# A change to a kernel

A Trainium2 kernel in raw Bass. Each change is traced through the code before it is run; then its result is given, and at the end why.

## The inputs

From the reference program:

~~~python
D_MODEL = 1024
BATCH = 1
SEQ = 256
DEPTH = 1
DEC_BATCH = 1
DEC_SEQ = 64
PAST_LEN = 512
CHUNK = 64
N_META = 16
Q_BLOCK = 128
M_HEADS = 4
M_DK = D_MODEL // M_HEADS
M_DV = D_MODEL // M_HEADS
M_QK = M_HEADS * M_DK
M_V = M_HEADS * M_DV
CONV_W = 4
A_HEADS = 8
NOPE_DIM = 128
ROPE_DIM = 64
V_HEAD = 128
Q_LORA = 3 * D_MODEL // 8
KV_LORA = D_MODEL // 4
ROPE_THETA = 10000.0
ATTN_SCALE = (NOPE_DIM + ROPE_DIM) ** -0.5
N_EXPERTS = 32
TOP_K = 4
D_FF = D_MODEL
SWIGLU_LIMIT = 7.0
SWIGLU_ALPHA = 1.702
MOE_BLOCK = 128
EPS = 1e-6
IN_SIZES = (2 * M_QK, M_V, M_V, M_HEADS, M_HEADS, Q_LORA, KV_LORA, ROPE_DIM, D_MODEL, D_MODEL)
IN_SPLITS = tuple(int(s) for s in np.cumsum(IN_SIZES)[:-1])
D_IN = int(sum(IN_SIZES))
kernel_name = 'hybrid_mlstm_mla_moe_stream_step'
~~~

The reference program's inputs, by name, type and shape:

~~~text
x_prompt: float32 [1, 256, 1024]
x_sample: float32 [1, 64, 1024]
cache_kv_latent: float32 [1, 1, 512, 256]
cache_k_rope: float32 [1, 1, 512, 64]
state_mlstm_C: float32 [1, 1, 4, 256, 256]
state_mlstm_n: float32 [1, 1, 4, 256]
state_mlstm_m: float32 [1, 1, 4]
state_conv: float32 [1, 1, 3, 2048]
meta_tokens: float32 [16, 1024]
g_mix_norm: float32 [1, 1024]
w_in: float32 [1, 1024, 6856]
b_if: float32 [1, 8]
w_conv: float32 [1, 4, 2048]
b_conv: float32 [1, 2048]
g_mh_norm: float32 [1, 1024]
w_proj_a: float32 [1, 1024, 1024]
g_q_norm: float32 [1, 384]
g_kv_norm: float32 [1, 256]
w_uq: float32 [1, 384, 1536]
w_uk: float32 [1, 256, 8, 128]
w_uv: float32 [1, 256, 8, 128]
w_proj_b: float32 [1, 1024, 1024]
w_out: float32 [1, 1024, 1024]
g_ffn_norm: float32 [1, 1024]
w_router: float32 [1, 1024, 32]
b_router: float32 [1, 32]
w_gate_up: float32 [1, 32, 1024, 2048]
b_gate_up: float32 [1, 32, 2048]
w_down: float32 [1, 32, 1024, 1024]
b_down: float32 [1, 32, 1024]
g_final_norm: float32 [1024]
~~~

## The kernel

This version passes the check below. Parts that the changes do not touch are left out, as marked.

~~~python
import concourse.bass as bass
import numpy as np
from concourse import mybir
from contextlib import ExitStack
F32 = mybir.dt.float32
I32 = mybir.dt.int32
U32 = mybir.dt.uint32
ALU = mybir.AluOpType
ACT = mybir.ActivationFunctionType
AX = mybir.AxisListType
D = 1024
KD = D // 128
TS, TM, TX = 64, 16, 256
TP = TM + TX
NT = TS + TP
PAST = 512
ROWS = [(0, 128), (128, 128), (256, NT - 256)]
CHUNKS = [(0, 64), (64, 16)] + [(80 + 64 * c, 64) for c in range(4)]
KEYS = [(64, 128), (192, 128), (320, 16), (0, 64)]
MH, AH = 4, 8
NOPE, ROPE, KVL, QL = 128, 64, 256, 384
NE, TOPK, BLK = 32, 4, 64
MAXB = NE + NT * TOPK // BLK
NB1 = MAXB + 2
SCALE = float(np.float32((NOPE + ROPE) ** -0.5))
EPS = 1e-6
LIMIT, ALPHA = 7.0, 1.702
NEG = -1e30
CONST_AT = {}
# ... lines 30 to 34 left out
CONST_N = _at
def constants():
    c = np.zeros((128, CONST_N), np.float32)
    def put(name, a):
        o, n = CONST_AT[name]
        c[:a.shape[0], o:o + n] = a
    put("ident", np.eye(128))
    put("ones", np.ones((128, 128)))
    put("below", np.triu(np.ones((128, 128)), 1))
    half = ROPE // 2
    pos = np.concatenate([TM + PAST + np.arange(TS), np.arange(TP)]).astype(np.float32)
    freq = np.float32(10000.0) ** (-np.arange(half, dtype=np.float32) / np.float32(half))
    ang = (pos[None, :] * freq[:, None].astype(np.float32)).astype(np.float32)
    put("cos", np.concatenate([np.cos(ang), np.cos(ang)]))
    put("sin", np.concatenate([-np.sin(ang), np.sin(ang)]))
    put("swap", np.roll(np.eye(ROPE), half, axis=0))
    mask = np.zeros((64, NT))
    for c0, n in CHUNKS:
# ... lines 53 to 58 left out
    put("expert", np.tile(np.arange(NE), (128, 1)))
    put("block", np.tile(np.arange(NB1), (128, 1)))
    put("lane", np.arange(128)[:, None] - 32 * np.arange(4)[None, :])
    return c
PANELS = (["ifq", "kv"] + [f"qk{i}" for i in range(4)] + ["v0", "v1", "o0", "o1", "uq0", "uq1", "ukuv"]
          + [f"g{i}" for i in range(4)] + ["pa0", "pa1", "pb0", "pb1", "wo0", "wo1"])
SLOT = 4096
UPSLOT, DNSLOT = [4, 5, 3, 0], [1, 2]
def by_chunk(pair, h, src):
    return [(pair[:, TS * h:TS * h + TS], src[:, 0:TS]),
            (pair[:, 2 * TS + TM * h:2 * TS + TM * h + TM], src[:, TS:TS + TM]),
            (pair[:, 2 * (TS + TM):2 * NT].rearrange("p (c h t) -> p c h t", c=4, h=2)[:, :, h, :],
             src[:, TS + TM:NT].rearrange("p (c t) -> p c t", c=4))]
def units(hp):
    return [(hp, c) for c in range(6)]
def job_list():
# ... lines 75 to 94 left out
    for hp in range(4):
# ... lines 96 to 100 left out
        for n in range(len(u) + 2):
            if n < len(u):
                j += [("sc",) + u[n] + (p,) for p in range(2 if u[n][1] == 0 else 1)]
            if n >= 2:
                j += [("ol",) + u[n - 2]]
            if 1 <= n <= len(u):
                j += [("pT",) + u[n - 1] + (p,) for p in range(2 if u[n - 1][1] == 0 else 1)]
        j += [("ov", hp, h) for h in (0, 1)]
    j += [("g", i) for i in range(16)]
# ... lines 110 to 115 left out
JOBS = job_list()
JOB = {name: n for n, name in enumerate(JOBS)}
assert len(JOB) == len(JOBS)
def qcol(col):
    return col if col < TS else col + 3
def build(nc, i, o, x_rows_dram, y_rows_dram):
    with ExitStack() as ctx:
        def sb(name, shape, dt=F32):
            return ctx.enter_context(nc.sbuf_tensor(name, shape, dt))
        def sem(name):
            return ctx.enter_context(nc.semaphore(name))
# ... lines 127 to 152 left out
        def cst(name, rows=128):
            at, n = CONST_AT[name]
            return const[0:rows, at:at + n]
        def r3(ap, a):
            return ap.rearrange("p (a b) -> p a b", a=a)
# ... lines 158 to 176 left out
        R_IG, R_LF, R_B, R_A, R_MX, R_WI, R_DN, R_WK = (rows4[:, n, :] for n in range(8))
# ... lines 178 to 184 left out
        C = r3(r_c[:, 0:2056], 8)
# ... lines 186 to 208 left out
        def small(n, rows=128):
            a = tab_at[0]
            tab_at[0] += n
            assert tab_at[0] <= 16 * (NT + 3)
            return r_qk[0:rows, a:a + n]
# ... lines 214 to 229 left out
        be = small(NB1)
        bei = small(NB1)
        nbi = small(2)
        firsti = small(NE)
        pick = r3(small(4 * BLK), 4)
        xg = r3(r_kv[:, 0:512], 8)
        hidT = r3(r_kv[:, 512:1024], 4)
        gt = r_kv[:, 1024:1536]
        up = r_kv[:, 2048:2560]
        sg = r_o[:, 0:512]
        gateT = r_o[0:NE, 1024:1024 + NT]
        hid = r_v[:, 0:512]
        xrow = r_v[0:BLK, 1216:2240]
        yrow = r_xt[:, 1280:1792]
        def up_w(k):
            at = UPSLOT[k // 2] * SLOT + 2 * D * (k % 2)
            return ring[:, at:at + 2 * D]
        def dn_w(j):
            at = DNSLOT[j // 2] * SLOT + 2 * D * (j % 2)
            return ring[:, at:at + 2 * D].rearrange("p (h f) -> p h f", h=2)
        V_GMIX, V_BCONV, V_WCONV, V_GMH, V_GQ, V_GKV, V_N0 = 0, 8, 24, 88, 96, 99, 101
        NVEC = 109
        banks = [ctx.enter_context(nc.psum_tensor(f"bank{b}", [128, 512], F32)) for b in range(8)]
        bank_full = [sem(f"bank_full{b}") for b in range(8)]
        bank_free = [sem(f"bank_free{b}") for b in range(8)]
        def bank(name):
            return banks[JOB[name] % 8]
        def filled(eng, *name):
            n = JOB[name]
            eng.wait_ge(bank_full[n % 8], n // 8 + 1)
        def taken(eng, *name):
            n = JOB[name]
            eng.wait_ge(bank_free[n % 8], n // 8 + 1)
# ... lines 263 to 265 left out
        slot_in = [sem(f"slot_in{n}") for n in range(4)]
        up_in = [sem(f"up_in{n}") for n in range(8)]
        dn_in = [sem(f"dn_in{n}") for n in range(4)]
        (rms_v, rms_s, xn_ready, cq_ready, kv_ready, kr_ready, low_v, low_s, conv_done, sig_ready, qk_ready,
         tail_done, pad_set, ones_set, n_set, lg_d, lg_a, gates_x, gates4, wprev_ready, e_ready, q_scaled, hs_v, hs_s,
# ... lines 271 to 276 left out
        m_glu, gates_set = sem("m_glu"), sem("gates_set")
        (m_xrow, m_gath, m_xg, m_gt, m_sig, m_hid, m_yrow, m_gate, m_up, m_down, m_store, m_dve, m_pick, m_turn, m_hidT,
         fin_v, fin_ss, fin_s, fin_out, all_out) = map(sem, (
             "m_xrow", "m_gath", "m_xg", "m_gt", "m_sig", "m_hid", "m_yrow", "m_gate", "m_up", "m_down", "m_store",
             "m_dve", "m_pick", "m_turn", "m_hidT", "fin_v", "fin_ss", "fin_s", "fin_out", "all_out"))
        m_rows_in, m_read = sem("m_rows_in"), sem("m_read")
        desti_set, blocks_out, x_sent = sem("desti_set"), sem("blocks_out"), sem("x_sent")
        yrow_free, zero_set, rows_zeroed = sem("yrow_free"), sem("zero_set"), sem("rows_zeroed")
        fin_y = [sem(f"fin_y{t}") for t in range(3)]
        dve_step, act_step = sem("dve_step"), sem("act_step")
        def pslot(p, n):
            return ring[:, (p % 4) * SLOT:(p % 4) * SLOT + n]
# ... lines 289 to 300 left out
        for p, name in enumerate(PANELS):
# ... lines 302 to 309 left out
            elif name[:2] == "uq":
                PV[name] = r3(pslot(p, 3 * 768), 3)
                c = int(name[2])
                loads[name] = [(PV[name], i["w_uq"][0].rearrange("(k p) c -> p k c", p=128)[
                    :, :, 768 * c:768 * c + 768])]
            else:
                v = pslot(p, 4096)
                PV["uk"], PV["uv"] = r3(v[:, 0:2048], 2), r3(v[:, 2048:4096], 2)
# ... lines 318 to 331 left out
        def panel_here(eng, name):
            eng.wait_ge(slot_in[PANELS.index(name) % 4], need[name])
# ... lines 334 to 337 left out
        def _(sp):
# ... lines 339 to 359 left out
            sp.dma_start(b_if[:, :], i["b_if"].rearrange("a (j h) -> h (a j)", h=4),
                         allow_slow_non_contiguous=True).then_inc(ld_mem, 16)
            sp.dma_start(mst[:, 0:1], i["state_mlstm_m"].rearrange("a b h -> h (a b)"),
                         allow_slow_non_contiguous=True).then_inc(ld_mem, 16)
            sp.dma_start(C[:, :, 0:256], i["state_mlstm_C"][0, 0].rearrange("h (b p) e -> p (h b) e", p=128)
                         ).then_inc(ld_mem, 16)
# ... lines 366 to 382 left out
            sp.dma_start(x1[0:80, 2, :], i["x_prompt"][0, 176:256, :]).then_inc(ld_x1, 16)
            sp.dma_start(up_w(0), gu[:, 0, 0, :]).then_inc(up_in[0], 16)
            sp.dma_start(up_w(1), gu[:, 0, 1, :]).then_inc(up_in[1], 16)
            sp.dma_start(up_w(2), gu[:, 0, 2, :]).then_inc(up_in[2], 16)
            sp.dma_start(up_w(3), gu[:, 0, 3, :]).then_inc(up_in[3], 16)
            filled(sp, "yb", 7)
            sp.dma_start(g_ffn_b, i["g_ffn_norm"].broadcast_to([128, D])).then_inc(ld_late, 16)
            sp.dma_start(up_w(4), gu[:, 0, 4, :]).then_inc(up_in[4], 16)
            sp.dma_start(up_w(5), gu[:, 0, 5, :]).then_inc(up_in[5], 16)
            sp.dma_start(up_w(6), gu[:, 0, 6, :]).then_inc(up_in[6], 16)
            sp.dma_start(up_w(7), gu[:, 0, 7, :]).then_inc(up_in[7], 16)
            sp.wait_ge(stored, 16 * 14)
            sp.dma_start(bd_rows, i["b_down"][0]).then_inc(ld_late, 16)
# ... lines 396 to 400 left out
            for j in range(4):
                sp.dma_start(dn_w(j), dn[:, 0, :, j, :]).then_inc(dn_in[j], 16)
            sp.wait_ge(moe_tab, 1)
            with sp.Fori(1, NE) as e:
                before = sp.value_load(firsti[0:1, bass.ds(e, 1)].bitcast(I32), min_val=0, max_val=MAXB)
                for k in range(8):
                    sp.wait_ge(m_up, before * 7 + min(k, 6) + 1)
                    sp.dma_start(up_w(k), gu[:, bass.ds(e, 1), k, :].rearrange("p a f -> p (a f)")
                                 ).then_inc(up_in[k], 16)
                for j in range(4):
                    sp.wait_ge(m_down, before * 4 + j + 1)
                    sp.dma_start(dn_w(j), dn[:, bass.ds(e, 1), :, j, :].rearrange("p a h f -> p (a h) f")
                                 ).then_inc(dn_in[j], 16)
        @block.tensor
        def _(pe):
            def begin(*name):
                n = JOB[name]
                if n >= 8:
                    pe.wait_ge(bank_free[n % 8], n // 8)
                return banks[n % 8]
            def end(ins, *name):
                ins.then_inc(bank_full[JOB[name] % 8], 1)
            def group(out, pairs, **kw):
                for n, (l, r) in enumerate(pairs):
                    ins = pe.matmul(out, l, r, start=(n == 0), stop=(n == len(pairs) - 1), **kw)
                return ins
            def turn(out, src):
                return pe.transpose(out, src, ident[0:src.shape[0], 0:src.shape[0]])
            pe.wait_ge(ld_const, 16)
            pe.wait_ge(ld_vec, 192)
            b = begin("vecT")
            end(turn(b[:, 0:NVEC], vec_rows[0:NVEC, :]), "vecT")
            b = begin("convT")
            end(turn(b[:, 0:48], conv_rows[:, :]), "convT")
            for t, (c0, n) in enumerate(ROWS):
                pe.wait_ge(xn_ready, t + 1)
                for s in range(2):
                    b = begin("xT", t, s)
                    for k in range(4):
                        ins = turn(b[:, n * k:n * k + n], xn_rows[0:n, t, 128 * (4 * s + k):128 * (4 * s + k) + 128])
                    end(ins, "xT", t, s)
            def project(name, panel, at, m, src=xT, kk=KD):
                b = begin(*name)
                end(group(b[0:m, 0:NT], [(PV[panel][:, k, at:at + m], src[:, k, :]) for k in range(kk)]), *name)
# ... lines 445 to 463 left out
            for n in range(16):
                if n == 8:
                    pe.wait_ge(kv_ready, 2)
                    pe.wait_ge(kr_ready, 1)
                    for t, (c0, m) in enumerate(KEYS):
                        b = begin("kvrow", t)
                        turn(b[0:m, 0:128], lat[:, 0, c0:c0 + m])
                        turn(b[0:m, 128:256], lat[:, 1, c0:c0 + m])
                        end(turn(b[0:m, 256:320], krT[:, c0:c0 + m]), "kvrow", t)
                panel_here(pe, f"qk{n // 4}")
                project(("qk", n), f"qk{n // 4}", 128 * (n % 4), 128)
# ... lines 475 to 482 left out
            for c, (c0, m) in enumerate(CHUNKS):
                for q, row in enumerate((R_A, R_DN, R_WK)):
                    at = 12 * c + 4 * q
                    ins = turn(b[0:m, at:at + 4], row[:, c0:c0 + m])
            end(ins, "cols")
            for n in range(8):
# ... lines 489 to 491 left out
            b = begin("convrow")
            end(turn(b[0:96, 0:128], tail[:, :, :, :].rearrange("p a b c -> p (a b c)")), "convrow")
            for n in range(8):
                panel_here(pe, f"o{n // 4}")
# ... lines 496 to 499 left out
            def heads_turned(c):
                m = CHUNKS[c][1]
                pe.wait_ge(hn_ready, c + 1)
                b = begin("hT", c)
                for k in range(8):
                    ins = turn(b[:, 64 * k:64 * k + m],
                               num[0:m, c % 2, k // 2, 128 * (k % 2):128 * (k % 2) + 128])
                end(ins, "hT", c)
            for c, (c0, m) in enumerate(CHUNKS):
                q0 = qcol(c0)
                for s in range(2):
                    b = begin("krow", c, s)
                    for k in range(4):
                        ins = turn(b[0:m, 128 * k:128 * k + 128], qk[:, 8 + 4 * s + k, q0:q0 + m])
                    end(ins, "krow", c, s)
                for s in range(2):
                    b = begin("vrow", c, s)
                    for k in range(4):
                        ins = turn(b[0:m, 128 * k:128 * k + 128], vT[:, 4 * s + k, c0:c0 + m])
                    end(ins, "vrow", c, s)
                b = begin("s", c)
# ... lines 521 to 529 left out
                if c == 0:
                    pe.wait_ge(ones_set, 1)
                    pe.wait_ge(ld_mem, 64)
                    pe.wait_ge(n_set, 1)
                else:
                    for n in range(8):
                        taken(pe, "upd", c - 1, n)
# ... lines 537 to 547 left out
                if c in (0, 5):
                    for n in range(8):
                        taken(pe, "upd", c, n)
                    b = begin("nT", c)
                    end(turn(b[0:8, 0:128], C[:, :, 256]), "nT", c)
                if c:
                    heads_turned(c - 1)
            heads_turned(5)
            pe.wait_ge(ld_cache, 32)
            for t in range(4):
                b = begin("cacheT", t)
                turn(b[:, 0:128], cache_row[:, t, 0:128])
                turn(b[:, 128:256], cache_row[:, t, 128:256])
                end(turn(b[0:64, 256:384], cache_row[:, t, 256:320]), "cacheT", t)
            for t in range(4):
                taken(pe, "cacheT", t)
                taken(pe, "kvrow", t)
            panel_here(pe, "ukuv")
            for hp in range(4):
                b = begin("ukT", hp)
                for h in (0, 1):
                    for r in (0, 1):
                        at = 128 * (2 * hp + h)
                        ins = turn(b[:, 256 * h + 128 * r:256 * h + 128 * r + 128], PV["uk"][:, r, at:at + 128])
                end(ins, "ukT", hp)
                w = f"uq{hp // 2}"
# ... lines 574 to 591 left out
                def scores(hp, c):
                    c0, m = CHUNKS[c]
                    ql_ = [qlat[:, r, 2 * c0:2 * c0 + 2 * m] for r in (0, 1)]
                    qr_ = qr[:, 2 * c0:2 * c0 + 2 * m]
                    parts = [(cache_lat, 0, PAST, cache_kr), (lat, 0, TS, krT)] if c == 0 else \
                        [(lat, TS, c0 + m - TS, krT)]
                    for p, (kl, k0, n, kr_) in enumerate(parts):
                        b = begin("sc", hp, c, p)
                        end(group(b[0:2 * m, 0:n], [(ql_[r], kl[:, r, k0:k0 + n]) for r in (0, 1)]
                                  + [(qr_, kr_[:, k0:k0 + n])]), "sc", hp, c, p)
                def key_tiles(c):
                    if c == 0:
                        return [(0, k, 128, cache_row[:, k, :]) for k in range(4)] + [(1, 4, TS, kvrow[:, 3, :])]
                    n = sum(CHUNKS[c]) - TS
                    return [(0, k, min(128, n - 128 * k), kvrow[:, k, :]) for k in range((n + 127) // 128)]
                def turn_probs(hp, c):
                    u, m, sizes = 6 * hp + c, CHUNKS[c][1], key_tiles(c)
                    pr = prob[0:2 * m, u % 2, :]
                    pe.wait_ge(pnorm, u + 1)
                    for p in range(sizes[-1][0] + 1):
                        b = begin("pT", hp, c, p)
                        for pp, k, n, _ in sizes:
                            if pp == p:
                                ins = turn(b[0:n, 128 * (k % 4):128 * (k % 4) + 2 * m], pr[:, 128 * k:128 * k + n])
                        end(ins, "pT", hp, c, p)
                def attend(hp, c):
                    u, m, sizes = 6 * hp + c, CHUNKS[c][1], key_tiles(c)
                    pt = pT[:, u % 2, :, :]
                    for p in range(sizes[-1][0] + 1):
                        taken(pe, "pT", hp, c, p)
                    b = begin("ol", hp, c)
                    for r in (0, 1):
                        ins = group(b[:, 128 * r:128 * r + 2 * m],
                                    [(row[0:n, 128 * r:128 * r + 128], pt[0:n, k, 0:2 * m]) for _, k, n, row in sizes])
                    end(ins, "ol", hp, c)
# ... lines 627 to 642 left out
                project(("g", n), f"g{n // 4}", 128 * (n % 4), 128)
            for c in range(6):
                taken(pe, "hT", c)
            for n in range(8):
                panel_here(pe, f"pa{n // 4}")
                project(("ya", n), f"pa{n // 4}", 128 * (n % 4), 128, oT)
            for hp in range(4):
                for h in (0, 1):
                    taken(pe, "ov", hp, h)
            for n in range(8):
                panel_here(pe, f"pb{n // 4}")
                project(("yb", n), f"pb{n // 4}", 128 * (n % 4), 128, ovT)
            pe.wait_ge(mix_a, 8)
            for t, (c0, m) in enumerate(ROWS):
                for s in range(2):
                    panel_here(pe, f"wo{s}")
                    b = begin("out", t, s)
                    end(group(b[0:m, :], [(mixed[:, k, c0:c0 + m], PV[f"wo{s}"][:, k, :]) for k in range(8)]),
                        "out", t, s)
            for t, (c0, m) in enumerate(ROWS):
                pe.wait_ge(x2_ready, t + 1)
                for s in range(2):
                    b = begin("x2T", t, s)
                    for k in range(4):
                        ins = turn(b[:, m * k:m * k + m], x2[0:m, t, 128 * (4 * s + k):128 * (4 * s + k) + 128])
                    end(ins, "x2T", t, s)
            pe.wait_ge(ld_late, 64)
            for t, (c0, m) in enumerate(ROWS):
                for s in range(2):
                    taken(pe, "x2T", t, s)
                b = begin("lg", t)
                end(group(b[0:m, 0:NE], [(x2T[:, k, c0:c0 + m], w_rt[:, k, :]) for k in range(8)]), "lg", t)
            pe.wait_ge(chosen_set, 3)
            for t, (c0, m) in enumerate(ROWS):
                b = begin("pos", t)
                pairs = [(cst("ones")[0:ROWS[s][1], 0:m], chosen[0:ROWS[s][1], s, :]) for s in range(t)]
                pairs += [(cst("below")[0:m, 0:m], chosen[0:m, t, :])]
                end(group(b[0:m, 0:NE], pairs), "pos", t)
            b = begin("cnt")
            end(group(b[:, 0:NE], [(cst("ones")[0:n, :], chosen[0:n, t, :]) for t, (_, n) in enumerate(ROWS)]), "cnt")
            for t, (c0, m) in enumerate(ROWS):
                pe.wait_ge(gates_set, t + 1)
                b = begin("gT", t)
                end(turn(b[0:NE, 0:m], gmat[0:m, t, :]), "gT", t)
            for t, (c0, m) in enumerate(ROWS):
                taken(pe, "gT", t)
                for s in range(2):
                    b = begin("bd", t, s)
                    end(group(b[0:m, :], [(gateT[:, c0:c0 + m], bd_rows[:, 512 * s:512 * s + 512])]), "bd", t, s)
            xt_bank, ht_bank, gate_bank, up_bank, out_bank = (banks[n] for n in range(5))
            def tokens_turned():
                for k in range(8):
                    ins = turn(xt_bank[:, BLK * k:BLK * k + BLK], xrow[:, 128 * k:128 * k + 128])
                ins.then_inc(m_gath, 1)
            pe.wait_ge(moe_tab, 1)
            taken(pe, "cnt")
            for t in range(3):
                taken(pe, "pos", t)
                for s in range(2):
                    taken(pe, "bd", t, s)
            nb = pe.value_load(nbi[0:1, 0:1].bitcast(I32), min_val=NE, max_val=MAXB)
            pe.wait_ge(m_xrow, 16)
            tokens_turned()
            def half(bank, t):
                return bank[BLK * t:BLK * t + BLK, :]
            def bias(b):
                pe.wait_ge(m_pick, b + 1)
                for q in range(4):
                    pe.matmul(half(gate_bank if q < 2 else up_bank, q % 2), pick[:, q, :], bgu[:, :],
                              start=True, stop=False, skip_group_check=True)
            bias(0)
            with pe.Fori(0, nb) as b:
                e = pe.value_load(bei[0:1, bass.ds(b, 1)].bitcast(I32), min_val=0, max_val=NE - 1)
                pe.wait_ge(m_xg, b + 1)
                for k in range(6):
                    pe.wait_ge(up_in[k], 16 * e + 16)
                    w = up_w(k)
                    for q in range(4):
                        ins = pe.matmul(half(gate_bank if q < 2 else up_bank, q % 2), xg[:, k, :],
                                        w[:, 512 * q:512 * q + 512], start=False, stop=False, skip_group_check=True)
                    ins.then_inc(m_up, 1)
                for k in (6, 7):
                    pe.wait_ge(up_in[k], 16 * e + 16)
                for bank_, q0, done in ((gate_bank, 0, m_gate), (up_bank, 2, m_up)):
                    for k in (6, 7):
                        for t in range(2):
                            ins = pe.matmul(half(bank_, t), xg[:, k, :],
                                            up_w(k)[:, 512 * (q0 + t):512 * (q0 + t) + 512], start=False,
                                            stop=(k == 7), skip_group_check=True)
                    ins.then_inc(done, 1)
                pe.wait_ge(m_xrow, 16 * b + 32)
                pe.sem_inc(m_rows_in, 1)
                tokens_turned()
                pe.wait_ge(m_read, b + 1)
                bias(b + 1)
                pe.wait_ge(m_hid, b + 1)
                for j in range(4):
                    ins = turn(ht_bank[:, 128 * j:128 * j + 128], hid[:, 128 * j:128 * j + 128])
                ins.then_inc(m_turn, 1)
                pe.wait_ge(m_hidT, b + 1)
                pe.wait_ge(yrow_free, b + 1)
                for j in range(4):
                    pe.wait_ge(dn_in[j], 16 * e + 16)
                    w = dn_w(j)
                    for h in range(2):
                        for t in range(2):
                            ins = pe.matmul(half(out_bank, t), hidT[:, j, BLK * h:BLK * h + BLK],
                                            w[:, h, 512 * t:512 * t + 512], start=(j == 0 and h == 0),
                                            stop=(j == 3 and h == 1), skip_group_check=True)
                    ins.then_inc(m_down, 1)
        @block.scalar
        def _(act):
            steps = [0]
            def step(ins):
                steps[0] += 1
                ins.then_inc(act_step, 1)
                act.wait_ge(act_step, steps[0])
            def take(ins, *name):
                n = JOB[name]
                ins.then_inc(bank_free[n % 8], 1)
                act.wait_ge(bank_free[n % 8], n // 8 + 1)
            def signal(ins, s, v):
                ins.then_inc(s, 1)
                act.wait_ge(s, v)
            def copy(out, src, scale=1.0):
                return act.activation(out, src, ACT.Copy, scale=scale)
            act.wait_ge(ld_x, 80)
            for t, (_, n) in enumerate(ROWS):
                signal(act.activation(xn_rows[0:n, t, :], x_rows[0:n, t, :], ACT.Square, accum_out=ss[0:n, t:t + 1]),
                       rms_s, t + 1)
            for t, (_, n) in enumerate(ROWS):
                act.wait_ge(rms_v, t + 1)
                signal(act.activation(ss[0:n, t:t + 1], ss[0:n, t:t + 1], ACT.Sqrt), rms_s, 4 + t)
            filled(act, "vecT")
            take(copy(vec[:, 0:NVEC], bank(("vecT",))[:, 0:NVEC]), "vecT")
            filled(act, "convT")
            take(copy(convst[:, :, :], bank(("convT",))[:, 0:48].rearrange("p (j c) -> p j c", j=3)), "convT")
            for n in range(3):
                filled(act, "cq", n)
                signal(act.activation(sq[:, n, :], bank(("cq", n))[:, 0:NT], ACT.Square), cq_ready, n + 1)
                take(copy(cq[:, n, :], bank(("cq", n))[:, 0:NT], vec[:, V_GQ + n:V_GQ + n + 1]), "cq", n)
            for n in range(2):
                filled(act, "ckv", n)
                signal(act.activation(sq[:, 3 + n, :], bank(("ckv", n))[:, 0:NT], ACT.Square), cq_ready, n + 4)
                take(copy(lat[:, n, :], bank(("ckv", n))[:, 0:NT]), "ckv", n)
            filled(act, "kr")
            take(copy(kr_raw, bank(("kr",))[0:64, 0:NT]), "kr")
            for n, r in enumerate((rq, rk)):
                act.wait_ge(low_v, n + 1)
                signal(act.activation(r, r, ACT.Sqrt), low_s, n + 1)
            act.wait_ge(lg_d, 1)
            signal(act.activation(R_MX, R_A, ACT.Exp), lg_a, 1)
            act.wait_ge(lg_d, 2)
            signal(act.activation(R_MX, R_MX, ACT.Ln), lg_a, 2)
            act.wait_ge(gates_x, 1)
            step(act.activation(R_WI, R_WI, ACT.Exp, scale=-1.0))
            step(act.activation(R_DN, R_DN, ACT.Exp, scale=-1.0))
            signal(act.activation(R_WK, R_WK, ACT.Exp), gates4, 1)
            def sigmoid_qk(n):
                act.wait_ge(conv_done, n + 1)
                if n >= 2:
                    act.wait_ge(qk_ready, n - 1)
                signal(act.activation(sig[:, n % 2, :], qk[:, n, :], ACT.Sigmoid), sig_ready, n + 1)
            act.wait_ge(pad_set, 1)
            for n in range(16):
                if n == 8:
                    for t, (c0, m) in enumerate(KEYS):
                        filled(act, "kvrow", t)
                        take(copy(kvrow[0:m, t, :], bank(("kvrow", t))[0:m, 0:320]), "kvrow", t)
                filled(act, "qk", n)
                if n >= 2:
                    act.wait_ge(conv_done, n - 1)
                    act.wait_ge(tail_done, n - 1)
                p = bank(("qk", n))
                step(copy(u_pad[:, n % 2, 0:3], convst[:, :, n]))
                step(copy(u_pad[:, n % 2, 3:67], p[:, 0:64]))
                take(copy(u_pad[:, n % 2, 70:342], p[:, 64:NT]), "qk", n)
                if n:
                    sigmoid_qk(n - 1)
            sigmoid_qk(15)
# ... lines 823 to 838 left out
            for c, (c0, m) in enumerate(CHUNKS):
                if c:
                    taken(act, "s", c - 1)
                for h in range(4):
                    signal(act.activation(wexp[0:m, h, 0:m], emat[0:m, h, c0:c0 + m], ACT.Exp,
                                          bias=colT[0:m, c, 0, h:h + 1]), e_ready, 4 * c + h + 1)
                if c >= 2:
                    filled(act, "upd", c - 2, 7)
# ... lines 847 to 876 left out
            for hp in range(4):
                filled(act, "ukT", hp)
                take(copy(ukT[:, :, :], bank(("ukT", hp))[:, :].rearrange("p (h r) -> p h r", h=2)), "ukT", hp)
                for n in range(4):
                    filled(act, "ql", hp, n)
                    for j, (dst, src) in enumerate(by_chunk(qlat[:, n % 2, :], n // 2, bank(("ql", hp, n))[:, 0:NT])):
                        if j < 2:
                            step(copy(dst, src))
                        else:
                            take(copy(dst, src), "ql", hp, n)
                for c in range(7):
                    if c < 6:
                        u, m = 6 * hp + c, CHUNKS[c][1]
                        act.wait_ge(pmax, u + 1)
                        if u >= 2:
                            filled(act, "pT", (u - 2) // 6, (u - 2) % 6, 1 if (u - 2) % 6 == 0 else 0)
                        parts = [(0, PAST), (PAST, TS)] if c == 0 else [(0, CHUNKS[c][0] + m - TS)]
                        for p, (at, n) in enumerate(parts):
                            take(act.activation(prob[0:2 * m, u % 2, at:at + n], bank(("sc", hp, c, p))[0:2 * m, 0:n],
                                                ACT.Exp, bias=st[0:2 * m, u % 2, 3:4], scale=SCALE,
                                                accum_out=st[0:2 * m, u % 2, 4 + p:5 + p]), "sc", hp, c, p)
                    if c:
# ... lines 899 to 904 left out
                        if c == 1:
                            take(copy(pT[:, u % 2, 0:4, :], p), "pT", hp, 0, 0)
                            filled(act, "pT", hp, 0, 1)
                            take(copy(pT[0:64, u % 2, 4, :], bank(("pT", hp, 0, 1))[0:64, 0:128]), "pT", hp, 0, 1)
                        else:
                            f, rest = n // 128, n % 128
                            if f:
# ... lines 912 to 935 left out
            act.wait_ge(moe_tab, 1)
            nb = act.value_load(nbi[0:1, 0:1].bitcast(I32), min_val=NE, max_val=MAXB)
            def tokens():
                return copy(xg[:, :, :], banks[0][:, :].rearrange("p (k s) -> p k s", k=8))
            act.wait_ge(m_gath, 1)
            signal(tokens(), m_xg, 1)
            with act.Fori(0, nb) as b:
                act.wait_ge(m_gt, b + 1)
                act.activation(sg, gt, ACT.Sigmoid, scale=ALPHA).then_inc(m_sig, 1)
                act.wait_ge(m_gath, b + 2)
                tokens().then_inc(m_xg, 1)
                act.wait_ge(m_turn, b + 1)
                copy(hidT[:, :, :], banks[1][:, :].rearrange("p (j s) -> p j s", j=4)).then_inc(m_hidT, 1)
                act.wait_ge(m_down, 4 * b + 4)
                copy(yrow, banks[4][:, :]).then_inc(m_yrow, 1)
                act.wait_ge(m_yrow, b + 1)
# ... lines 952 to 960 left out
        def _(dve):
            steps = [0]
            def step(ins):
                steps[0] += 1
                ins.then_inc(dve_step, 1)
                dve.wait_ge(dve_step, steps[0])
            def take(ins, *name):
                n = JOB[name]
                ins.then_inc(bank_free[n % 8], 1)
                dve.wait_ge(bank_free[n % 8], n // 8 + 1)
            def signal(ins, s, v):
                ins.then_inc(s, 1)
                dve.wait_ge(s, v)
            def ts(out, a, s1, op0, s2=None, op1=ALU.bypass):
                return dve.tensor_scalar(out, a, s1, s2, op0, op1)
            def tt(out, a, b, op):
                return dve.tensor_tensor(out, a, b, op)
            def stt(out, a, s, b, op0, op1):
                return dve.scalar_tensor_tensor(out=out, in0=a, scalar=s, in1=b, op0=op0, op1=op1)
# ... lines 980 to 1028 left out
            for c, (c0, m) in enumerate(CHUNKS):
                s, e = slice(c0, c0 + m), slice(c0 + m - 1, c0 + m)
                step(dve.tensor_tensor_scan(R_MX[:, s], R_A[:, s], R_A[:, s], mst[:, c:c + 1], ALU.max, ALU.max))
                new = 8 if c == 0 else c + 1
                step(tt(mst[:, new:new + 1], R_B[:, e], R_MX[:, e], ALU.add))
                step(ts(R_WI[:, s], R_MX[:, s], mst[:, c:c + 1], ALU.subtract))
                step(ts(R_WK[:, s], R_A[:, s], R_MX[:, e], ALU.subtract))
            signal(tt(R_DN, R_B, R_MX, ALU.add), gates_x, 1)
            def silu(n):
                dve.wait_ge(sig_ready, n + 1)
                signal(stt(qk[:, n, :], qk[:, n, :], 1.0 if n < 8 else 1.0 / 16, sig[:, n % 2, :],
                           ALU.mult, ALU.mult), qk_ready, n + 1)
            for n in range(16):
                taken(dve, "qk", n)
                u = u_pad[:, n % 2, :]
                def w(j):
                    return vec[:, V_WCONV + 16 * j + n:V_WCONV + 16 * j + n + 1]
# ... lines 1046 to 1065 left out
            def heads_out(c):
                c0, m = CHUNKS[c]
                filled(dve, "hT", c)
                take(tt(oT[:, :, c0:c0 + m],
                        bank(("hT", c))[:, :].rearrange("p (k t) -> p k t", k=8)[:, :, 0:m],
                        oT[:, :, c0:c0 + m], ALU.mult), "hT", c)
            dve.wait_ge(wprev_ready, 4)
            for c, (c0, m) in enumerate(CHUNKS):
# ... lines 1074 to 1080 left out
                for h in range(4):
                    q = qk[:, 2 * h:2 * h + 2, q0:q0 + m]
                    ins = tt(q, q, wib[:, h:h + 1, c0:c0 + m].broadcast_to([128, 2, m]), ALU.mult)
                    if h < 3:
                        step(ins)
                    else:
                        signal(ins, q_scaled, c + 1)
                for h in range(4):
# ... lines 1089 to 1099 left out
                for n in range(8):
                    filled(dve, "upd", c, n)
                    p = bank(("upd", c, n))[:, 0:257]
                    if c == 1:
                        take(dve.tensor_copy(C[:, n, :], p), "upd", c, n)
                    else:
                        take(stt(C[:, n, :], C[:, n, :], wprev[:, n // 2, c:c + 1], p, ALU.mult, ALU.add),
                             "upd", c, n)
# ... lines 1108 to 1110 left out
                for h in range(4):
                    ins = ts(num[0:m, c % 2, h, 0:256], num[0:m, c % 2, h, 0:256], hs[0:m, 5, h:h + 1], ALU.mult)
                    if h < 3:
                        step(ins)
                    else:
                        signal(ins, hn_ready, c + 1)
                if c:
                    heads_out(c - 1)
            heads_out(5)
            for hp in range(4):
                for h in (0, 1):
# ... lines 1122 to 1128 left out
                    for j, ((dst, a), (_, b)) in enumerate(zip(by_chunk(qr, h, qx[:, h, :]), by_chunk(qr, h, qtmp))):
                        ins = tt(dst, a, b, ALU.add)
                        if j < 2:
                            step(ins)
                        else:
                            signal(ins, q_ready, 2 * hp + h + 1)
                for c in range(8):
                    if c < 6:
                        u, m = 6 * hp + c, CHUNKS[c][1]
                        s = st[0:2 * m, u % 2, :]
                        parts = [PAST, TS] if c == 0 else [CHUNKS[c][0] + m - TS]
                        for p, n in enumerate(parts):
                            filled(dve, "sc", hp, c, p)
# ... lines 1142 to 1145 left out
                    if 1 <= c <= 6:
                        u, (c0, m) = 6 * hp + c - 1, CHUNKS[c - 1]
                        n = PAST + TS if c == 1 else c0 + m - TS
                        s = st[0:2 * m, u % 2, :]
                        for p in range(2 if c == 1 else 1):
                            taken(dve, "sc", hp, c - 1, p)
                        if c == 1:
# ... lines 1153 to 1156 left out
                    if c >= 2:
# ... lines 1158 to 1160 left out
                        for r in (0, 1):
                            ins = dve.tensor_copy(olat[:, r, :, c0:c0 + m],
                                                  p[:, r, :].rearrange("p (h t) -> p h t", h=2))
                            if r:
                                take(ins, "ol", hp, c - 2)
                            else:
                                step(ins)
            for n in range(8):
# ... lines 1169 to 1207 left out
            cnt = bank(("cnt",))[:, 0:NE]
            step(ts(nblk, cnt, float(BLK), ALU.is_gt, 1.0, ALU.add))
            more = range(2 * BLK, NT, BLK)
            for n in more:
                ins = stt(nblk, cnt, float(n), nblk, ALU.is_gt, ALU.add)
                if n == more[-1]:
                    take(ins, "cnt")
                else:
                    step(ins)
            step(dve.tensor_tensor_scan(pend, cst("ones")[:, 0:NE], nblk, 0.0, ALU.mult, ALU.add))
            step(tt(start, pend, nblk, ALU.subtract))
            for t, (_, m) in enumerate(ROWS):
                step(stt(posm[0:m, t, :], start[0:m, :], float(BLK), posm[0:m, t, :], ALU.mult, ALU.add))
                for k in range(4):
                    step(dve.tensor_tensor_reduce(t32[0:m, :], onehot[0:m, t, k, :], posm[0:m, t, :], 1.0, 0.0,
# ... lines 1223 to 1228 left out
            step(ts(be, be, float(NE - 1), ALU.min))
            step(dve.tensor_copy(bei[0:1, :].bitcast(I32), be[0:1, :]))
            step(ts(start[0:1, :], start[0:1, :], 1.0, ALU.subtract, 0.0, ALU.max))
            step(dve.tensor_copy(firsti[0:1, :].bitcast(I32), start[0:1, :]))
            signal(dve.tensor_copy(nbi[0:1, 0:1].bitcast(I32), pend[0:1, NE - 1:NE]), moe_tab, 1)
            for t, (_, m) in enumerate(ROWS):
                dve.wait_ge(gate_e, t + 1)
# ... lines 1236 to 1239 left out
                for k in (1, 2, 3):
                    ins = stt(g, onehot[0:m, t, k, :], gate[0:m, t, k:k + 1], g, ALU.mult, ALU.add)
                    if k < 3:
                        step(ins)
                    else:
                        signal(ins, gates_set, t + 1)
            for t, (c0, m) in enumerate(ROWS):
# ... lines 1247 to 1253 left out
            dve.wait_ge(stored, 16 * 14)
            nb = dve.value_load(nbi[0:1, 0:1].bitcast(I32), min_val=NE, max_val=MAXB)
            dve.wait_ge(moe_tab, 1)
            lane = cst("lane").unsqueeze(2).broadcast_to([128, 4, BLK])
            signal(ts(pick[:, :, :], lane, be[:, 0:1], ALU.is_equal), m_pick, 1)
            with dve.Fori(0, nb) as b:
                dve.wait_ge(m_gate, b + 1)
                ts(gt, banks[2][:, :], LIMIT, ALU.min).then_inc(m_gt, 1)
                ts(pick[:, :, :], lane, be[:, bass.ds(dve.snap(b + 1), 1)], ALU.is_equal).then_inc(m_pick, 1)
                dve.wait_ge(m_up, 7 * b + 7)
                ts(up, banks[3][:, :], LIMIT, ALU.min, -LIMIT, ALU.max).then_inc(m_read, 1)
                dve.wait_ge(m_sig, b + 1)
# ... lines 1266 to 1268 left out
                dve.wait_ge(m_dve, b + 1)
                stt(hid, up, 1.0, gt, ALU.add, ALU.mult).then_inc(m_hid, 1)
                dve.wait_ge(m_hid, b + 1)
                dve.wait_ge(m_pick, b + 2)
                dve.wait_ge(moe_tab, 1)
                dve.nop()
            for t, (_, m) in enumerate(ROWS):
                dve.wait_ge(fin_y[t], 64)
                for k in range(4):
                    y = ring[0:m, (4 * t + k) * D:(4 * t + k + 1) * D]
                    ins = stt(x1[0:m, t, :], y, gate[0:m, t, k:k + 1], x1[0:m, t, :], ALU.mult, ALU.add)
                    if k < 3:
                        step(ins)
                    else:
                        signal(ins, fin_v, 2 * t + 1)
                r = ss[0:m, 12 + t:13 + t]
# ... lines 1285 to 1290 left out
        def _(pool):
            pool.memset(u_pad[:, :, 67:70], 0.0).then_inc(pad_set, 1)
            zero = r_c[0:BLK, 3084:3084 + D]
            pool.memset(zero, 0.0).then_inc(zero_set, 1)
            pool.wait_ge(zero_set, 1)
            pool.dma_start(y_rows_dram[NE * BLK:MAXB * BLK, :].rearrange("(b s) d -> s b d", s=BLK),
                           zero.unsqueeze(1).broadcast_to([BLK, MAXB - NE, D])).then_inc(rows_zeroed, 16)
            filled(pool, "xT", 2, 1)
            ones = vrow.rearrange("p c (h e) -> p c h e", h=4)[:, :, :, 256]
            pool.memset(ones, 1.0).then_inc(ones_set, 1)
            for n in range(16):
                b0, b1 = (MAXB + 2) * n // 16, (MAXB + 2) * (n + 1) // 16
                pool.dma_start(x_rows_dram[b0 * BLK:b1 * BLK, :].rearrange("(b s) d -> s b d", s=BLK),
                               zero.unsqueeze(1).broadcast_to([BLK, b1 - b0, D])).then_inc(rows_zeroed, 16)
                taken(pool, "qk", n)
                pool.tensor_copy(tail[:, 0, :, n], u_pad[:, n % 2, 64:67])
                pool.tensor_copy(tail[:, 1, :, n], u_pad[:, n % 2, 339:342]).then_inc(tail_done, 1)
            def store(dst, src, s=stored):
                pool.dma_start(dst, src).then_inc(s, 16)
            for t, (c0, m) in enumerate(KEYS):
                taken(pool, "kvrow", t)
                if t < 3:
                    store(o["p_lat"][0, 0, c0 - TS:c0 - TS + m, :], kvrow[0:m, t, 0:256])
                    store(o["p_kr"][0, 0, c0 - TS:c0 - TS + m, :], kvrow[0:m, t, 256:320])
                else:
                    store(o["s_lat"][0, 0], kvrow[0:m, t, 0:256])
                    store(o["s_kr"][0, 0], kvrow[0:m, t, 256:320])
# ... lines 1318 to 1321 left out
            for w, name in enumerate(("s_m", "p_m")):
                pool.dma_start(o[name][0].rearrange("b h -> h b"), mst[:, 8 - 2 * w:9 - 2 * w],
                               allow_slow_non_contiguous=True).then_inc(stored, 16)
            for c, w in ((0, "s"), (5, "p")):
                for n in range(8):
# ... lines 1327 to 1331 left out
            for t, (_, m) in enumerate(ROWS):
                pool.wait_ge(desti_set, t + 1)
                for k in range(4):
                    pool.indirect_dma_start(
                        x_rows_dram[:, :], bass.IndirectOffsetOnAxis(ap=desti[0:m, t, k:k + 1].bitcast(U32), axis=0),
                        x2[0:m, t, :], None).then_inc(x_sent, 16)
            pool.wait_ge(x_sent, 16 * 12)
            pool.dma_start(xrow, x_rows_dram[0:BLK, :]).then_inc(m_xrow, 16)
            pool.wait_ge(moe_tab, 1)
            nb = pool.value_load(nbi[0:1, 0:1].bitcast(I32), min_val=NE, max_val=MAXB)
            pool.sem_inc(yrow_free, 1)
            pool.wait_ge(m_gath, 1)
            pool.dma_start(xrow, x_rows_dram[BLK:2 * BLK, :]).then_inc(m_xrow, 16)
            with pool.Fori(0, nb) as b:
                src = x_rows_dram[bass.ds(pool.snap(b * BLK + 2 * BLK), BLK), :]
                dst = y_rows_dram[bass.ds(pool.snap(b * BLK), BLK), :]
                pool.wait_ge(m_gath, b + 2)
                pool.wait_ge(moe_tab, 1)
                pool.dma_start(xrow, src).then_inc(m_xrow, 16)
                pool.wait_ge(m_yrow, b + 1)
                pool.wait_ge(moe_tab, 1)
                for h in range(2):
                    pool.dma_start(dst[:, 512 * h:512 * h + 512], yrow[BLK * h:BLK * h + BLK, :]).then_inc(m_store, 16)
                pool.wait_ge(m_store, 32 * b + 32)
                pool.sem_inc(yrow_free, 1)
            pool.wait_ge(m_store, 32 * nb)
            pool.wait_ge(m_xrow, 16 * nb + 32)
            word = u_pad[0:1, 0, 67:68]
            pool.tensor_tensor(word, word, word, ALU.add).then_inc(blocks_out, 1)
            pool.wait_ge(blocks_out, 1)
            for t, (_, m) in enumerate(ROWS):
                for k in range(4):
                    pool.indirect_dma_start(
                        ring[0:m, (4 * t + k) * D:(4 * t + k + 1) * D], None, y_rows_dram[:, :],
                        bass.IndirectOffsetOnAxis(ap=desti[0:m, t, k:k + 1].bitcast(U32), axis=0)
                    ).then_inc(fin_y[t], 16)
            for t in range(3):
# ... lines 1369 to 1372 left out
                elif t == 1:
                    store(o["y_p"][0, 48:176, :], x1[:, 1, :])
                else:
                    store(o["y_p"][0, 176:256, :], x1[0:80, 2, :])
            pool.wait_ge(stored, 16 * 18)
            pool.wait_ge(stored_c, 32)
            pool.wait_ge(x_sent, 16 * 12)
INS = ["x_prompt", "x_sample", "cache_kv_latent", "cache_k_rope", "state_mlstm_C", "state_mlstm_n", "state_mlstm_m",
# ... lines 1381 to 1383 left out
OUTS = [("y_p", (1, TX, D)), ("y_s", (1, TS, D)), ("p_lat", (1, 1, TP, KVL)), ("p_kr", (1, 1, TP, ROPE)),
# ... lines 1385 to 1387 left out
def kernel(**inputs):
    import concourse.bacc as bacc
    from concourse.bass_utils import run_bass_kernel_spmd as run
    nc = bacc.Bacc("TRN2", target_bir_lowering=False, num_devices=1)
    arrays, i, o = {}, {}, {}
    for name in INS:
        arrays["in_" + name] = np.ascontiguousarray(inputs[name])
    arrays["in_consts"] = constants()
    for name, a in arrays.items():
        i[name[3:]] = nc.dram_tensor(name, a.shape, F32, kind="ExternalInput").ap()
    for name, shape in OUTS:
        o[name] = nc.dram_tensor("out_" + name, shape, F32, kind="ExternalOutput").ap()
    x_rows_dram = nc.dram_tensor("x_rows", ((MAXB + 2) * BLK, D), F32).ap()
    y_rows_dram = nc.dram_tensor("y_rows", (MAXB * BLK, D), F32).ap()
# ... lines 1402 to 1405 left out
~~~

## The check

Each version is built for the chip and then run in the instruction-level simulator with its race detector on. The run must end, and the outputs must be finite and agree with the reference within bounds. A version can fail by a data race, a semaphore race, a deadlock, NaN or inf, wrong values, a read of memory that it has not written, or a refusal by the build. The simulator fills memory that was never written with NaN and refuses most reads of bytes that still belong to an earlier tile.

## Change 1, to the kernel above

~~~diff
--- before.py
+++ after.py
@@ -710,17 +710,14 @@
                 for q in range(4):
                     pe.matmul(half(gate_bank if q < 2 else up_bank, q % 2), pick[:, q, :], bgu[:, :],
                               start=True, stop=False, skip_group_check=True)
-            bias(0)
-            with pe.Fori(0, nb) as b:
-                e = pe.value_load(bei[0:1, bass.ds(b, 1)].bitcast(I32), min_val=0, max_val=NE - 1)
-                pe.wait_ge(m_xg, b + 1)
-                for k in range(6):
-                    pe.wait_ge(up_in[k], 16 * e + 16)
-                    w = up_w(k)
-                    for q in range(4):
-                        ins = pe.matmul(half(gate_bank if q < 2 else up_bank, q % 2), xg[:, k, :],
-                                        w[:, 512 * q:512 * q + 512], start=False, stop=False, skip_group_check=True)
-                    ins.then_inc(m_up, 1)
+            def gate_up(k, e):
+                pe.wait_ge(up_in[k], 16 * e + 16)
+                w = up_w(k)
+                for q in range(4):
+                    ins = pe.matmul(half(gate_bank if q < 2 else up_bank, q % 2), xg[:, k, :],
+                                    w[:, 512 * q:512 * q + 512], start=False, stop=False, skip_group_check=True)
+                ins.then_inc(m_up, 1)
+            def gate_up_end(e):
                 for k in (6, 7):
                     pe.wait_ge(up_in[k], 16 * e + 16)
                 for bank_, q0, done in ((gate_bank, 0, m_gate), (up_bank, 2, m_up)):
@@ -730,26 +727,52 @@
                                             up_w(k)[:, 512 * (q0 + t):512 * (q0 + t) + 512], start=False,
                                             stop=(k == 7), skip_group_check=True)
                     ins.then_inc(done, 1)
+            def hidden_turned(b):
+                pe.wait_ge(m_hid, b + 1)
+                for j in range(4):
+                    ins = turn(ht_bank[:, 128 * j:128 * j + 128], hid[:, 128 * j:128 * j + 128])
+                ins.then_inc(m_turn, 1)
+            def down(j, e):
+                pe.wait_ge(dn_in[j], 16 * e + 16)
+                w = dn_w(j)
+                for h in range(2):
+                    for t in range(2):
+                        ins = pe.matmul(half(out_bank, t), hidT[:, j, BLK * h:BLK * h + BLK],
+                                        w[:, h, 512 * t:512 * t + 512], start=(j == 0 and h == 0),
+                                        stop=(j == 3 and h == 1), skip_group_check=True)
+                ins.then_inc(m_down, 1)
+            bias(0)
+            pe.wait_ge(m_xg, 1)
+            for k in range(6):
+                gate_up(k, 0)
+            gate_up_end(0)
+            last = pe.snap(nb - 1)
+            with pe.Fori(0, last) as b:
+                e = pe.value_load(bei[0:1, bass.ds(b, 1)].bitcast(I32), min_val=0, max_val=NE - 1)
+                e1 = pe.value_load(bei[0:1, bass.ds(pe.snap(b + 1), 1)].bitcast(I32), min_val=0, max_val=NE - 1)
                 pe.wait_ge(m_xrow, 16 * b + 32)
                 pe.sem_inc(m_rows_in, 1)
                 tokens_turned()
                 pe.wait_ge(m_read, b + 1)
                 bias(b + 1)
-                pe.wait_ge(m_hid, b + 1)
-                for j in range(4):
-                    ins = turn(ht_bank[:, 128 * j:128 * j + 128], hid[:, 128 * j:128 * j + 128])
-                ins.then_inc(m_turn, 1)
+                hidden_turned(b)
                 pe.wait_ge(m_hidT, b + 1)
                 pe.wait_ge(yrow_free, b + 1)
-                for j in range(4):
-                    pe.wait_ge(dn_in[j], 16 * e + 16)
-                    w = dn_w(j)
-                    for h in range(2):
-                        for t in range(2):
-                            ins = pe.matmul(half(out_bank, t), hidT[:, j, BLK * h:BLK * h + BLK],
-                                            w[:, h, 512 * t:512 * t + 512], start=(j == 0 and h == 0),
-                                            stop=(j == 3 and h == 1), skip_group_check=True)
-                    ins.then_inc(m_down, 1)
+                down(0, e)
+                pe.wait_ge(m_xg, b + 2)
+                for j in range(3):
+                    gate_up(2 * j, e1)
+                    gate_up(2 * j + 1, e1)
+                    down(j + 1, e)
+                gate_up_end(e1)
+            pe.wait_ge(m_xrow, 16 * nb + 16)
+            pe.sem_inc(m_rows_in, 1)
+            tokens_turned()
+            hidden_turned(last)
+            pe.wait_ge(m_hidT, nb)
+            pe.wait_ge(yrow_free, nb)
+            for j in range(4):
+                down(j, NE - 1)
         @block.scalar
         def _(act):
             steps = [0]
~~~

### Trace

1. The hunks in order.
 - Lines 710–720: the per-block loop head goes. The gate and up matmuls for k 0–5 become `gate_up(k, e)`: `up_in[k]`, the ring up slots, `xg`, banks 2 and 3, `m_up`.
 - The k 6, 7 part becomes `gate_up_end(e)`: `m_gate`, the seventh `m_up`.
 - `hidden_turned(b)`: `m_hid`, `hid`, bank 1, `m_turn`.
 - `down(j, e)`: `dn_in[j]`, `hidT`, bank 4, `m_down`.
 - Prologue: `bias(0)`, `m_xg` 1, and all of block 0's gate and up with expert 0.
 - Loop `pe.Fori(0, last)`, `last = pe.snap(nb - 1)`: tokens of b+1, bias b+1, turn of hidden b, then down of b interleaved with gate and up of b+1. A new `e1` is read from `bei`.
 - Tail: `m_xrow`, a last `tokens_turned`, `hidden_turned(last)`, `m_hidT`, `yrow_free`, and down with expert `NE - 1`. The last `m_read` wait and `bias(nb)` are gone.

2. Constant experts. Is block 0 always expert 0, and block nb-1 always expert 31? `step(ts(nblk, cnt, float(BLK), ALU.is_gt, 1.0, ALU.add))` gives every expert at least one block, even with count 0. `pend` is the running sum and `nb` is `pend[NE-1]`. So block 0 lies in expert 0's range, and block nb-1 in expert 31's. The lines computing `be` are partly left out, but the printed clamp to `NE - 1` agrees. `down(j, NE - 1)` waits for 16*31+16 = 512. SP posts one load per `dn_in[j]` before its loop and 31 inside, 32*16 = 512. This closes.

3. `e1` index. `bei` has `NB1` entries; b runs to nb-2, so b+1 is at most nb-1. It is written before `moe_tab`, which PE has waited for. `nb` is at least 32, so `last` is at least 31 and the loop is not empty. `pool.snap(...)` and `dve.snap(b + 1)` are already used as indices in this way. Legal.

4. Can the earlier gate/up read starve on weights? SP is one queue: up loads of expert e wait for `m_up` at `before * 7 + min(k, 6) + 1`, then down loads wait for `m_down` at `before * 4 + j + 1`. Take one block per expert.
 - Trip 0: `gate_up(0, 1)` needs `up_in[0]` at 32. SP's first turn has before = 0 and waits for `m_up` 1 to 7, all reached by the prologue.
 - Trip 0's `down` needs `dn_in` at 16, loaded ahead of SP's loop.
 - Trip 1: `gate_up(0, 2)` needs expert 2's up loads, which sit behind expert 1's down loads, gated by `m_down` 1 to 4. Those were posted in trip 0; `m_up` 8 to 14 were too.
 - Trip b in general: expert b+1's up loads need `m_up` up to 7b+7 and earlier `m_down` up to 4b, all posted before trip b.
 With several blocks per expert, `before` is the last block of the previous expert, so the demand is no later. There is no cycle.

5. Can SP overwrite a weight still needed? Expert e+1's `up_w(k)` waits for the count posted by the last block of expert e, after its matmuls. For k = 6, 7 it is the seventh count, after both banks' matmuls. The Trainium skill (TensorE) states that matmuls complete in program order, so the count covers them. `m_up` still receives seven per block in the same order and `m_down` four. Up and down slots are disjoint: UPSLOT 4, 5, 3, 0 and DNSLOT 1, 2.

6. `xt_bank` and `xg`. Trip b's `tokens_turned` overwrites bank 0, last read by ACT copying block b, which posts `m_xg` b+1. Trip 0 has the prologue's `pe.wait_ge(m_xg, 1)`; trip b has trip b-1's `pe.wait_ge(m_xg, b + 2)`, that is b+1. The tail has the wait for nb from trip nb-2. ACT overwrites `xg` with block b+1 after `act.wait_ge(m_gath, b + 2)`; that count follows block b's `gate_up_end` on PE. `gate_up` of block b+1 then follows `m_xg` b+2. Both directions close.

7. Gate and up banks. `bias(b+1)` uses `start=True` on banks 2 and 3, so DVE must be done with block b. DVE reads bank 2 for `gt`, then bank 3 with `.then_inc(m_read, 1)`; PE waits for `m_read` at b+1 first. VectorE is strict FIFO by the Trainium skill (PSUM), so the later read's count covers the earlier read. The new gate/up comes after this bias on PE. Could the open accumulation be disturbed by the down matmuls and transposes now between? Those write banks 4 and 1; the Trainium skill says a `first_mm` clears one bank on the quadrants it writes. Banks 2 and 3 keep their bits. Halves 0–63 and 64–127 are separate quadrants.

8. Does `m_gate` b+2 now come early enough for DVE to overwrite something live? `gate_up_end(e1)` follows `down(3, e)` in the trip. So DVE's block b+1 starts after `hidden_turned(b)` and the bias that read `pick`. `hid` and `pick` are safe. `gt` was read by ACT for block b, and DVE waited `m_sig` b+1. DVE's `m_up` wait at 7b+7 cannot be met by block b+1's counts ahead of it, since these follow `m_read` b+1, posted after that wait.

9. `hidT`, bank 1, bank 4.
 - ACT writes `hidT` for b+1 only after its `act.wait_ge(m_down, 4 * b + 4)`.
 - Bank 1: `hidden_turned(b+1)` follows PE's wait for `m_hidT` b+1.
 - Bank 4: `down(0)` of trip b waits `yrow_free` b+1. Pool posts 1 up front and one after each block's store, which follows `m_yrow`. Trip 0 needs 1, trip 5 needs 6, the tail needs nb: 1 + (nb-1). Matches.
 - ACT holds at `m_down` 4b+4 while PE runs `gate_up` between downs; PE there needs only `m_xg` b+2 and weights, and ACT posts `m_xg` earlier in its own trip. No cycle.

10. Row DMAs. Pool posts `m_xrow` 16, 32, then 16b+48 in trip b after `m_gath` b+2. PE trip b waits 16b+32; the tail waits 16*nb+16, which pool trip nb-2 issues at its start after `m_gath` nb, posted in PE trip nb-2. Pool trip nb-1 needs `m_gath` nb+1, posted by the tail's `tokens_turned`; ACT's last trip needs the same. Only then is `xrow` overwritten. `m_rows_in` gets nb counts, as earlier.

11. Removed waits. `bias(nb)` goes along with its `m_pick` nb+1 and `m_read` nb waits. DVE still posts both and nothing reads banks 2, 3 afterward. DVE's final `pick` write comes after `m_gate` nb, so after the last bias read. The final ring gathers follow `m_store` 32*nb, hence all downs, hence every earlier up matmul in PE order. This closes.

12. The forecast is a pass. The riskiest access is `gate_up(…, e1)` reading `xg` and the next expert's weights inside block b. It is held by `pe.wait_ge(m_xg, b + 2)` and by `up_in`, whose loads depend only on counts posted before that trip. What remains is register use on PE from the added `e1` and snaps, which no printed line limits.

Verdict before the run: it passes the check (chance of passing: 88 in 100).

### Result

The version passed the check.

## Why change 1 passed

A near version deadlocked:

~~~text
DeadlockException: Deadlock detected!
simulate(): machine quiescent with 11 timeline(s) still parked — deadlock:
  The program has branches, so an instruction said to be still to come may never run.
  Core 0: PL is stuck at I-5849 (EventSemaphore, just before kernel.py:1370): m_gath (Sem182) is 39 and must be >= 40. Everything found on this core that adds to it has run; PE I-2553 (Matmult, kernel.py:428) is the last in program order.
  Core 0: ACT is stuck at I-3864 (Activation, kernel.py:788): m_gath (Sem182) is 39 and must be >= 40. Everything found on this core that adds to it has run; PE I-2553 (Matmult, kernel.py:428) is the last in program order.
[cut]
~~~

From that version to this one:

~~~diff
--- before.py
+++ after.py
@@ -766,4 +766,7 @@
                     down(j + 1, e)
                 gate_up_end(e1)
+            pe.wait_ge(m_xrow, 16 * nb + 16)
+            pe.sem_inc(m_rows_in, 1)
+            tokens_turned()
             hidden_turned(last)
             pe.wait_ge(m_hidT, nb)
~~~

Moving block 0's gate and up work ahead of the loop cut PE's loop to `pe.Fori(0, last)`, which is nb-1 trips. The Pool and ACT loops still run nb trips, and trip b of each waits for `m_gath` at b + 2. Their last trip therefore needs nb + 1.

`m_gath` gets one count from the `tokens_turned()` before the loop and one from each PE trip: 1 + (nb-1) = nb. The tail's `tokens_turned()`, behind `pe.wait_ge(m_xrow, 16 * nb + 16)`, supplies the missing count. Its rows have arrived, because Pool trip nb-2 brings `m_xrow` to 16(nb-2)+48 = 16nb+16.

The near version lacks exactly those three lines. Its message has `m_gath` at 39, with Pool and ACT both waiting for 40. That fits nb = 39: 1 + 38 counts against 38 + 2. ACT's copy to `hidT` stands after that wait, so PE likely parks at `pe.wait_ge(m_hidT, nb)`; the cut message does not show it.

The rule is plain counting from the code: the highest wait in the consumers' trips must not exceed the counts that the producer posts. The earlier start itself is held by `pe.wait_ge(m_xg, b + 2)`, by `m_read` before `bias(b + 1)`, and by weight loads gated on counts posted in earlier trips.

On a chip. No chip run of this version is shown, and a pass in the simulator leaves that open.

The trace in hindsight. The forecast was right. Step 10 decided it: the tail's `tokens_turned` gives `m_gath` nb+1, which Pool's and ACT's last trips need, and the near version's 39 against 40 is that count missing. Step 4 (7b+7 and 4b), step 9 (1 + (nb-1)) and step 10 (16nb+16) all agree with the code. Step 2 leaned partly on the left-out lines that compute `be`, and said so. The result settles the doubt in step 12 about PE registers, and the use of `pe.snap(nb - 1)` as a loop bound, for this build.

To carry over. When a producer's loop is shortened by a trip to pipeline it, recount every semaphore it posts against the last trip of each consumer whose loop keeps the old length, including a prefetch whose data nobody uses.
